# A change to a kernel

A Trainium2 kernel in raw Bass. Each change is traced through the code before it is run; then its result is given, and at the end why.

## The inputs

From the reference program:

~~~python
D_MODEL = 1024
BATCH = 1
SEQ = 512
DEPTH = 2
MLA_HEADS = 8
MLA_NOPE_DIM = 128
MLA_ROPE_DIM = 64
MLA_V_DIM = 128
MLA_Q_RANK = 384
MLA_KV_RANK = 256
ROPE_THETA = 10000.0
SWA_Q_HEADS = 16
SWA_KV_HEADS = 4
SWA_HEAD_DIM = 64
WINDOW = 128
REL_BUCKETS = 32
REL_MAX_DIST = 128
D_FF = 4 * D_MODEL
BLOCK = 128
LN_EPS = 1e-5
RMS_EPS = 1e-6
DEPTH_2 = 1
CHUNK = 64
Q_BLOCK = 128
EPS = 1e-6
MLSTM_HEADS = 4
MLSTM_HD = D_MODEL // MLSTM_HEADS
MLSTM_W = MLSTM_HEADS * MLSTM_HD
CONV_K = 4
DIFF_HEADS = 8
DIFF_HD = D_MODEL // (2 * DIFF_HEADS)
DIFF_W = DIFF_HEADS * 2 * DIFF_HD
RET_HEADS = 4
RET_HD = D_MODEL // RET_HEADS
RET_W = RET_HEADS * RET_HD
FFN_HIDDEN = -(-8 * D_MODEL // (3 * 256)) * 256
IN_SIZES = (MLSTM_W, MLSTM_W, MLSTM_W, MLSTM_W, MLSTM_HEADS, MLSTM_HEADS,
            DIFF_W, DIFF_W, DIFF_W,
            RET_W, RET_W, RET_W, RET_W,
            3 * D_MODEL)
N_IN = sum(IN_SIZES)
_drawn_inputs = setup_inputs
def setup_inputs(seed=0):
    out = dict(first_inputs(seed))
    for name, value in second_inputs(seed + 1).items():
        if name != "x":
            out[name + "_2"] = value
    return out
def setup_inputs(seed=0):
    import zlib
    import numpy as np
    out = dict(_drawn_inputs(seed))
    spreads = {}
    factors = {'mla_g_q': 8.0,
     'mla_g_kv': 8.0,
     'swa_sinks': 8.0,
     'rel_bias': 2.801,
     'diff_lambda_2': 4.661}
    for name, (base, spread) in spreads.items():
        noise = np.random.default_rng([zlib.crc32(name.encode()), seed]).standard_normal(out[name].shape)
        drawn = base * np.exp(spread * noise) if base else spread * noise
        out[name] = __import__('jax').numpy.asarray(drawn.astype(out[name].dtype))
    for name, factor in factors.items():
        out[name] = (out[name] * factor).astype(out[name].dtype)
    return out
~~~

## The kernel

This version passes the check below. Parts that the changes do not touch are left out, as marked.

~~~python
import numpy as np
from contextlib import ExitStack
P = 128
S = 512
T = S // P
D = 1024
KD = D // P
CH = 2048
MLA_HEADS, NOPE, ROPE, VDIM, QR, KVR = 8, 128, 64, 128, 384, 256
SWA_KV, SWA_DH, WINDOW, BUCKETS = 4, 64, 128, 32
SWA_G = 4
D_FF = 4 * D
# ... lines 13 to 15 left out
LN_EPS, RMS_EPS = 1e-5, 1e-6
MLA_SCALE = (NOPE + ROPE) ** -0.5
BIG = float(2.0 ** 100)
DIFF_SCALE = 64 ** -0.5
LAM_INIT = 0.2
# ... lines 21 to 27 stand in the diff
    ("ot", 0, 1, 2, 2, 0, 0),
    ("wo1", 4, 3, 2, 2, 2, 0),
    ("mlp1", 32, 8, 32, 0, 8, 16),
    ("pre", 0, 1, 2, 2, 0, 0),
# ... lines 32 to 34 left out
    ("ret", 16, 8, 32, 8, 4, 8),
# ... lines 36 to 43 left out
BASE, _at = {}, [0] * 6
for _name, *_n in PLAN:
    BASE[_name] = tuple(_at)
# ... lines 47 to 82 left out
class Tally:
    def __init__(self, sem):
        self.sem, self.base, self.k, self.i, self.per = sem, 0, 0, 0, 0
    def enter(self, i, per):
        self.base, self.k, self.i, self.per = self.base + self.k, 0, i, per
    def leave(self, n):
        assert self.k == self.per, (self.k, self.per)
        self.base, self.k, self.i, self.per = self.base + n * self.per, 0, 0, 0
# ... lines 91 to 96 left out
def build(nc, a, out):
# ... lines 98 to 100 left out
    ALU, ACT, AX = mybir.AluOpType, mybir.ActivationFunctionType, mybir.AxisListType
    ds = bass.ds
    ctx = ExitStack()
    def sb(name, shape, dt=F32):
        return ctx.enter_context(nc.sbuf_tensor(name, shape, dt))
    def sem(name):
        return ctx.enter_context(nc.semaphore(name))
    X = sb("X", [P, T, D])
    Y = sb("Y", [P, T, D])
    XH, XL = sb("XH", [P, KD, S], F32R), sb("XL", [P, KD, S], F32R)
    YH, YL = sb("YH", [P, KD, S], F32R), sb("YL", [P, KD, S], F32R)
    RAW = [sb(f"RAW{s}", [P, CH]) for s in range(2)]
    WH = [sb(f"WH{s}", [P, CH], F32R) for s in range(2)]
    WL = [sb(f"WL{s}", [P, CH], F32R) for s in range(2)]
    GB = sb("GB", [P, 2, D])
    ident, identR = sb("ident", [P, P]), sb("identR", [P, P], F32R)
    ones = sb("ones", [P, P])
    causalR, futureR = sb("causalR", [P, P], F32R), sb("futureR", [P, P], F32R)
# ... lines 119 to 123 left out
    scr = nc.dram_tensor("toeplitz", (16, P, 3 * P), F32, kind="Internal").ap()
    A = [ctx.enter_context(nc.psum_tensor(f"A{t}", [P, S], F32)) for t in range(4)]
    B = [ctx.enter_context(nc.psum_tensor(f"B{m}", [P, S], F32)) for m in range(2)]
    C = [ctx.enter_context(nc.psum_tensor(f"C{m}", [P, S], F32)) for m in range(2)]
    def cut(at, *shape):
        n = int(np.prod(shape))
        assert at + n <= 10240
        v = ar[:, at:at + n]
        if len(shape) == 2:
            v = v.rearrange("p (a b) -> p a b", a=shape[0])
        if len(shape) == 3:
            v = v.rearrange("p (a b c) -> p a b c", a=shape[0], b=shape[1])
        return v
    def grid(t, k, n, at=0):
        return t[:, at:at + k * n].rearrange("p (k n) -> p k n", k=k)
    def f32(ap):
        return ap.bitcast(F32)
    def tok(t):
        return slice(t * P, (t + 1) * P)
# ... lines 143 to 148 left out
    hi_ready, lo_ready = sem("hi_ready"), sem("lo_ready")
    chunk_done = sem("chunk_done")
    tok_done = sem("tok_done")
    feat_done = sem("feat_done")
    a_free = [sem(f"a_free{t}") for t in range(4)]
    b_free = [sem(f"b_free{m}") for m in range(2)]
    c_free = [sem(f"c_free{m}") for m in range(2)]
# ... lines 156 to 162 left out
    def s_(name):
        if name not in stage_sems:
            stage_sems[name] = sem(name)
        return stage_sems[name]
# ... lines 167 to 172 left out
    def norm(name, t):
        return T * NORMS.index(name) + t
    mlp_squared, mlp_hi, mlp_lo = sem("mlp_squared"), sem("mlp_hi"), sem("mlp_lo")
    def mlp_tile(name, n):
# ... lines 177 to 182 stand in the diff
    def eight_banks(a, b, c, a_first):
        four = [(A[t], a_free[t], a) for t in range(4)]
        rest = [(B[m], b_free[m], b // 2) for m in range(2)] + [(C[m], c_free[m], (c + 1 - m) // 2) for m in range(2)]
        return four + rest if a_first else rest + four
    def banks_of(name):
        phase, a, b, first = {"xt": ("xt", 0, 0, True), "ln0": ("wo0", 2, 0, False), "ln1": ("mlp0", 8, 32, False),
                              "ot": ("ot", 0, 0, True), "ln2": ("wo1", 2, 0, False), "pre": ("pre", 0, 0, False),
                              "yt": ("yt", 0, 0, True), "post": ("wout", 2, 0, False)}[name]
        _, ra, rb, n0, _, _ = BASE[phase]
# ... lines 192 to 196 left out
    def wait_tok(e, t, g, c):
        if t < 3:
            e.wait_ge(tok_done, 3 * g + t + 1)
        else:
            e.wait_ge(chunk_done, c + 1)
    def wait_feat(e, m, f, c):
        if m == 0:
            e.wait_ge(feat_done, f + 1)
        else:
            e.wait_ge(chunk_done, c + 1)
    cosT, sinT = xtmp[:, 0, :], xtmp[:, 1, :]
# ... lines 208 to 215 stand in the diff
    W_B, W_S, W_PT = cut(5120, 2, 4, 256), cut(7168, 2, 4, 256), cut(9216, 2, S)
    G_I, G_F, G_T, G_L = cut(0, S), cut(512, S), cut(1024, S), cut(1536, S)
    G_B, G_U, G_EM, G_0, G_M = cut(2048, S), cut(2560, S), cut(3072, S), cut(3584, S), cut(9232, S)
    L_Q, L_K, L_V, L_A = cut(0, 2, S), cut(1024, 2, S), cut(2048, T, 258), cut(3080, T, S)
    L_H, L_O, L_M = cut(5128, T, 256), cut(6152, T, 256), cut(7176, S)
    L_PRE, L_ACC, DECAY = cut(7688, 2, 516), cut(8720, S), cut(7176, 4, S)
    F_V, F_Q, F_K, F_A = cut(0, T, D), cut(4096, 2, S), cut(5120, 2, S), cut(6144, 2, S)
    F_P = [cut(7168, 2, S), GB[:, 0, :].rearrange("p (e n) -> p e n", e=2)]
    F_PT, F_H, ALIBI = cut(8192, T, S), xtmp[:, 0, :], xtmp[:, 1, :]
    F_O = GB[:, 1, :].rearrange("p (e n) -> p e n", e=2)
    DIFF_STEPS, HEADS = 32, 8
# ... lines 227 to 230 left out
    NM, SUM, RINV = 76, 84, 92
    W_MAX, W_NEG, W_SUM, W_ES, W_DEN, W_INV, NEGSINK, LAM = 100, 108, 116, 124, 132, 140, 148, 164
    NEGHALF, EPSILON = 168, 172
    U_COL, EM_COL, H_DEN, H_INV, H_SS, H_R, SLOPE = 192, 208, 224, 228, 232, 236, 240
    def stat(at, n=1):
        return st[:, at:at + n]
# ... lines 237 to 239 left out
    def _(sp):
        def load_x(t):
            sp.dma_start(X[:, t, :], a["x"][0, tok(t), :]).then_inc(x_in[t], 16)
        sp.dma_start(ident[:], a["c_ident"]).then_inc(ident_in, 16)
        def load(c, s, *pieces, more=None):
            if not isinstance(c, int) or c >= 2:
                sp.wait_ge(lo_ready, c - 1)
            for dst, src in pieces[:-1]:
                sp.dma_start(dst, src).then_inc(more or raw_more[s], 16)
            dst, src = pieces[-1]
            sp.dma_start(dst, src).then_inc(raw_in[s], 16)
        def rows(w):
            return w.rearrange("(k p) n -> p k n", p=P)
        def load_tokens(c0, w, halves=2):
# ... lines 254 to 266 left out
        for kh in range(2):
# ... lines 268 to 270 left out
        for kh in range(2):
            g, w, r0 = grid(RAW[kh], 4, 512), w_in[:, 4 * kh:4 * kh + 4, :], QR + KVR
            half = ROPE // 2
            load(2 + kh, slot(2 + kh),
                 (g[:, :, 256:320], w[:, :, r0:r0 + ROPE]), (g[:, :, 320:384], w[:, :, r0:r0 + ROPE]),
                 *[(g[:, :, 384 + half * q:384 + half * q + half],
                    w[:, :, r0 + half * (1 - q % 2):r0 + half * (1 - q % 2) + half]) for q in range(4)],
                 (g[:, :, 0:KVR], w[:, :, QR:QR + KVR]))
        c0 = BASE["pair"][0]
# ... lines 280 to 296 stand in the diff
        for j, src in enumerate((w_kv[:, :, 0:256], w_q[:, :, 0:256], w_kv[:, :, 256:512],
                                 w_q[:, :, 256:512], w_q[:, :, 512:768], w_q[:, :, 768:1024])):
            load(c0 + j, slot(c0 + j), (grid(RAW[slot(c0 + j)], 8, 256), src))
        load_tokens(BASE["wo1"][0], a["swa_w_o"][0])
        load_mlp(BASE["mlp1"][0], a["mlp_w_up"][1], a["mlp_w_down"][1])
        w = rows(a["w_in_2"][0])
        OFF = dict(mq=0, mk=D, mv=2 * D, mo=3 * D, gate_if=4 * D, dq=4 * D + 8, dk=5 * D + 8, dv=6 * D + 8,
                   rq=7 * D + 8, rk=8 * D + 8, rv=9 * D + 8, rg=10 * D + 8, gates=11 * D + 8)
        c0 = BASE["if"][0]
# ... lines 306 to 317 left out
        def load_mix(c0, n, w_o):
            for h in range(2):
                for kh in range(2):
                    c = c0 + 4 * h + kh
                    at = OFF["gates"] + n * D + 512 * h
# ... lines 323 to 331 left out
        c0 = BASE["diff"][0]
# ... lines 333 to 337 left out
        for n in range(2):
            c, at = c0 + HEADS + n, OFF["gates"] + D + 256 * n
            load(c, slot(c), (grid(RAW[slot(c)], 8, 256), w[:, :, at:at + 256]))
        c0, w_o = BASE["mix2"][0], rows(a["w_diff_out_2"][0])
        for n, (src, at) in enumerate(((w_o, 0), (w, OFF["gates"] + D + 512), (w_o, 512))):
# ... lines 343 to 346 left out
        c0, w_up, w_down = BASE["ffn"][0], rows(a["w_ffn_in_2"][0]), rows(a["w_ffn_out_2"][0])
# ... lines 348 to 364 left out
    def _(pe):
        def mm(dst, l, r, first, last):
            return nc.tensor.matmul(dst, l, r, start=first, stop=last)
        def mm3(dst, lh, ll, rh, rl, first, last):
            mm(dst, lh, rh, first, False)
            mm(dst, lh, rl, False, False)
            return mm(dst, ll, rh, False, last)
        def tokens(c, s, xh, xl, k0, nk, n, rnd, first=True, last=True, ready=None):
            pe.wait_ge(lo_ready, c + 1)
            wh, wl = grid(WH[s], nk, n), grid(WL[s], nk, n)
            for t in range(T):
                if first:
                    pe.wait_ge(a_free[t], rnd)
                for j in range(nk):
                    k = k0 + j
                    if ready and t == 0:
                        ready(k)
                    m = mm3(A[t][:, 0:n], xh[:, k, tok(t)], xl[:, k, tok(t)], wh[:, j, :], wl[:, j, :],
                            first and j == 0, last and j == nk - 1)
                if t == T - 1:
                    m.then_inc(chunk_done, 1)
                elif last:
                    m.then_inc(tok_done, 1)
        def tokens_full(c0, r0, xh, xl, ready=None):
# ... lines 389 to 392 left out
        def features(c, s, xh, xl, use, use1=None, ready=None):
            pe.wait_ge(lo_ready, c + 1)
            wh, wl = grid(WH[s], KD, 256), grid(WL[s], KD, 256)
# ... lines 396 to 408 left out
        def transposed_tiles(name, src, done):
            banks = banks_of(name)
# ... lines 411 to 421 left out
        def ready_of(name):
            banks = banks_of(name)
# ... lines 424 to 429 left out
        _, ra, rb, n0, _, _ = BASE["in"]
        for kh in range(2):
            tokens(kh, slot(kh), XH, XL, 4 * kh, 4, QR, ra, kh == 0, kh == 1, ready_of("xt"))
        for kh in range(2):
            c, s = 2 + kh, slot(2 + kh)
            pe.wait_ge(lo_ready, c + 1)
            wh, wl = grid(WH[s], 4, 512), grid(WL[s], 4, 512)
# ... lines 437 to 445 left out
            for m in range(2):
# ... lines 447 to 449 left out
                if m == 1:
                    r.then_inc(chunk_done, 1)
# ... lines 452 to 458 left out
        mm(C[(n0 + 1) % 2][0:16, 0:3 * P], RELB, ONEHOT, True, True).then_inc(s_("vec_t"), 1)
        for k in range(5):
            u = n0 + 2 + k
            pe.wait_ge(c_free[u % 2], u // 2)
            for t in range(T):
                pe.wait_ge(a_free[t], ra + (1 if k < 3 else 2))
                r = nc.tensor.transpose(C[u % 2][:, tok(t)], C_N[:, t, tok(k)], ident[:])
            r.then_inc(s_("in_t"), 1)
        c_all_free(pe, n0 + 7)
        pe.wait_ge(masks_done, 1)
# ... lines 469 to 526 stand in the diff
            c0, ra, rb, _, _, _ = BASE[name]
            with pe.Fori(0, 4) as i:
                c = c0 + 8 * i
                for j in range(4):
                    features(c + j, slot(c0 + j), XH, XL, rb // 2 + 4 * i + j, None, None if j else ready_of(before))
# ... lines 532 to 538 left out
        c0, ra, rb, n0, _, _ = BASE["swa"]
# ... lines 540 to 543 left out
        def query_part(p):
            g, m, half = 1 + p // 4, p // 2 % 2, p % 2
            c = c0 + 2 + g
            wh, wl = grid(WH[slot(c)], KD, 256), grid(WL[slot(c)], KD, 256)
            if p % 4 == 0:
                pe.wait_ge(lo_ready, c + 1)
# ... lines 550 to 555 left out
            if half:
                r.then_inc(chunk_done if m else feat_done, 1)
        def block_scores(j):
# ... lines 559 to 567 left out
            for q in range(2):
                for e in range(2):
                    rows = slice(64 * e, 64 * e + 64)
# ... lines 571 to 614 left out
        c0, _, rb, n0, _, _ = BASE["if"]
        s = slot(c0)
        pe.wait_ge(lo_ready, c0 + 1)
        wh, wl = grid(WH[s], KD, 256), grid(WL[s], KD, 256)
# ... lines 619 to 661 left out
        c0, ra, rb, n0, _, _ = BASE["ml"]
# ... lines 663 to 701 left out
        c0, ra, rb, n0, _, _ = BASE["ret"]
# ... lines 703 to 718 left out
        c0, ra, rb, n0, _, _ = BASE["diff"]
# ... lines 720 to 811 left out
        c0, ra, _, n0, _, _ = BASE["mix2"]
        for b in range(2):
            pe.wait_ge(c_free[b], (n0 - b) // 2)
# ... lines 815 to 818 left out
        for kh in range(2):
            tokens(c0 + 2 + kh, slot(c0 + 2 + kh), XH, XL, 4 * kh, 4, 512, ra + 1, kh == 0, kh == 1)
        for kh in range(2):
# ... lines 822 to 826 left out
        c, ra, rb, _, _, _ = BASE["ffn"]
        use, done = rb // 2, 0
        for n, tiles in enumerate((8, 8, 6)):
# ... lines 830 to 833 left out
            for h in range(2):
                for kh in range(2):
                    nk = min(4, tiles - 4 * kh)
                    pe.wait_ge(s_("ffn_y"), done - tiles + 4 * kh + nk)
# ... lines 838 to 840 left out
    def _(act):
        def split(c, per=0, i=0, more=None):
            if c >= CHUNKS:
                return
            s = slot(c)
            act.wait_ge(raw_in[s], 16 * (c // 2 + 1) + i * (16 * (per // 2)))
            if more is not None:
# ... lines 848 to 854 stand in the diff
        def hi_transposed(name, dst, g=None, b=None):
            for k, (bank, _, _) in enumerate(banks_of(name)):
                act.wait_ge(turned, turn(name, k + 1))
                if b is not None:
                    x = nc.scalar.activation(dst[:, k, :], bank[:], ACT.Identity, bias=vec[:, b + k:b + k + 1])
                else:
                    x = copy(dst[:, k, :], bank[:], 1.0 if g is None else vec[:, g + k:g + k + 1])
                x.then_inc(turned_hi, 1)
        act.wait_ge(ident_in, 16)
        copy(identR[:], ident[:]).then_inc(masks_done, 1)
# ... lines 865 to 867 left out
        split(2, more=16 * 6)
        act.wait_ge(s_("st_zero"), 1)
        def latents(n, wait, at, width):
            for t in range(T):
                wait(t)
                nc.scalar.activation(C_N[:, t, at:at + width], A[t][:, 0:width], ACT.Square, scale=width ** -0.5,
                                     accum_out=stat(SS + 4 * n + t)).then_inc(s_("in_ss"), 1)
            for t in range(T):
                act.wait_ge(s_("in_r"), 4 * n + t + 1)
                nc.scalar.activation(C_N[:, t, at:at + width], A[t][:, 0:width], ACT.Copy,
# ... lines 878 to 884 stand in the diff
        act.wait_ge(consts_done, 1)
        for k in range(5):
            act.wait_ge(s_("in_t"), k + 1)
            g = (GQ + k) if k < 3 else (GKV + k - 3)
# ... lines 889 to 927 stand in the diff
        def normalize(name, t):
            act.wait_ge(norm_root, norm(name, t + 1))
            nc.scalar.activation(Y[:, t, :], Y[:, t, :], ACT.Identity, scale=stat(RS + t),
                                 bias=stat(NMR + t)).then_inc(norm_scaled, 1)
        splits(BASE["wo0"][0] + 1, 3)
# ... lines 933 to 935 left out
        def mlp(name):
            c0, _, _, _, _, f0 = BASE[name]
            with act.Fori(0, 4) as i:
                for j in range(4):
                    split(c0 + j + 1, 8, i)
                    for m in range(2):
                        if m == 0:
                            act.wait_ge(feat_done, f0 + j + 1 + i * 4)
                        else:
                            act.wait_ge(chunk_done, c0 + j + 1 + i * 8)
                        nc.scalar.activation(R_T[:, m, :], B[m][:], ACT.Relu).then_inc(b_free[m], 1)
                        act.wait_ge(mlp_squared, mlp_tile(name, 0) + 8 * i + 2 * j + m + 1)
                        copy(YH[:, 2 * j + m, :], SQ_T[:, m, :]).then_inc(mlp_hi, 1)
# ... lines 949 to 954 left out
        c0, _, _, _, g0, f0 = BASE["swa"]
        split(c0 + 1)
        for m in range(2):
            wait_feat(act, m, f0, c0)
            copy(W_KG[0:64, 2 * m, :], B[m][0:64, :])
            copy(W_KG[64:128, 2 * m + 1, :], B[m][64:128, :]).then_inc(b_free[m], 1)
        split(c0 + 2)
        def query(g, m):
            act.wait_ge(feat_done, f0 + 2 + g) if m == 0 else act.wait_ge(chunk_done, c0 + (2 if g == 0 else 3 + g))
# ... lines 964 to 966 left out
        for t in range(T):
            wait_tok(act, t, g0, c0 + 2)
            copy(W_V[:, t, :], A[t][:, 0:256]).then_inc(a_free[t], 1)
        def block_exp(j):
            w, z = (2 * P if j % T else P), j % 2
            act.wait_ge(s_("swa_m"), j + 1)
            for h in range(4):
                nc.scalar.activation(W_S[:, z, h, 0:w], W_S[:, z, h, 0:w], ACT.Exp, bias=stat(W_NEG + 4 * z + h),
                                     accum_out=stat(W_SUM + 4 * z + h))
# ... lines 976 to 996 left out
        def mean_square(name, t):
            act.wait_ge(s_(name + "_x"), t + 1)
            nc.scalar.activation(Y[:, t, :], X[:, t, :], ACT.Square, scale=D ** -0.5,
                                 accum_out=stat(H_SS + t)).then_inc(s_(name + "_ss"), 1)
        def over_root(name, t):
            act.wait_ge(s_(name + "_r"), t + 1)
            copy(Y[:, t, :], X[:, t, :], stat(H_R + t)).then_inc(s_(name + "_n"), 1)
# ... lines 1004 to 1015 left out
        nc.scalar.activation(G_L, G_T, ACT.Exp, scale=-1.0).then_inc(s_("if_e"), 1)
        split(BASE["ml"][0] + 1)
        act.wait_ge(s_("if_e"), 1)
        nc.scalar.activation(G_L, G_L, ACT.Ln, bias=1.0).then_inc(s_("if_l"), 1)
        c0, ra, rb, n0, g0, f0 = BASE["ml"]
        def head_rms(name, i, inv):
            for t in range(T):
# ... lines 1023 to 1025 left out
                else:
                    act.wait_ge(s_(name + "_o"), T * i + t + 1)
                    copy(L_H[:, t, :], B[t % 2][:, 0:256]).then_inc(b_free[t % 2], 1)
                u = BASE[name][2] + 4 + t
                act.wait_ge(b_free[t % 2], u // 2 + 1 + i * 4)
                nc.scalar.activation(xtmp[:, t // 2, 256 * (t % 2):256 * (t % 2) + 256], L_H[:, t, :], ACT.Square, scale=256 ** -0.5,
                                     accum_out=stat(H_SS + t)).then_inc(s_(name + "_ss"), 1)
        def head_hi(name, i, n0):
            for m in range(2):
                act.wait_ge(s_(name + "_t"), 2 * i + m + 1)
                copy(YH[:, ds(i * 2 + m, 1), :].rearrange("p a n -> p (a n)"), C[(n0 + m) % 2][:]).then_inc(s_(name + "_hi"), 1)
        def head_tokens(i, func):
            for t in range(T):
                if t < 3:
                    act.wait_ge(tok_done, 3 * g0 + t + 1 + i * 3)
                else:
                    act.wait_ge(chunk_done, c0 + 4 + i * 4)
                copy(L_V[:, t, 0:256], A[t][:, 0:256])
# ... lines 1044 to 1050 stand in the diff
        def before_conv(i, j):
            for m in range(2):
                if m == 0:
                    act.wait_ge(feat_done, f0 + j + 1 + i * 2)
                else:
                    act.wait_ge(chunk_done, c0 + j + 1 + i * 4)
                copy(L_PRE[:, m, 3:3 + S], B[m][:]).then_inc(b_free[m], 1)
# ... lines 1058 to 1061 left out
        def mlstm_head(i, ahead):
# ... lines 1063 to 1067 left out
            for j in range(T):
                n = S - j * P
                act.wait_ge(s_("ml_w"), T * i + j + 1)
                nc.scalar.activation(L_A[:, j, 0:n], A[j][:, 0:n], ACT.Exp, scale=-1.0,
                                     bias=st[:, ds(i + (U_COL + 4 * j), 1)]).then_inc(a_free[j], 1)
# ... lines 1073 to 1083 left out
        nc.scalar.activation(G_EM, G_EM, ACT.Exp, scale=-1.0).then_inc(s_("if_g"), 1)
# ... lines 1085 to 1090 left out
        def mix(name, split_to):
            c0, _, _, _, g0, _ = BASE[name]
# ... lines 1093 to 1102 left out
        c0, ra, rb, n0, g0, f0 = BASE["ret"]
# ... lines 1104 to 1131 left out
        c0, _, _, _, g0, _ = BASE["dv"]
# ... lines 1133 to 1141 left out
        c0, ra, rb, n0, _, f0 = BASE["diff"]
# ... lines 1143 to 1202 left out
        c0, ra, _, _, g0, _ = BASE["mix2"]
# ... lines 1204 to 1216 left out
        c0, ra, _, _, g0, _ = BASE["wout"]
        def product_out(h, t):
            wait_tok(act, t, g0 + h, c0 + 2 * h + 1)
            nc.scalar.activation(SQUARES[:, t, 512 * h:512 * h + 512], A[t][:], ACT.Square, scale=D ** -0.5,
                                 accum_out=stat(SS + 4 * h + t))
            copy(Y[:, t, 512 * h:512 * h + 512], A[t][:]).then_inc(a_free[t], 1)
# ... lines 1223 to 1230 left out
        c, ra, rb, _, _, f0 = BASE["ffn"]
        use = rb // 2
        for n, tiles in enumerate((8, 8, 6)):
            with act.Fori(0, tiles // 2) as i:
                split(c + 1, 2, i)
                for m in range(2):
                    if m == 0:
                        act.wait_ge(feat_done, f0 + 1 + i * 2)
                    else:
                        act.wait_ge(chunk_done, c + 1 + i * 2)
                    nc.scalar.activation(SILU_T[:, m, :], B[m][:], ACT.Silu).then_inc(b_free[m], 1)
                split(c + 2, 2, i)
                for m in range(2):
                    act.wait_ge(b_free[m], use + 2 + i * 2)
                    copy(YH[:, ds(i * 2 + m, 1), :].rearrange("p a n -> p (a n)"), PROD_T[:, m, :]).then_inc(s_("ffn_hi"), 1)
# ... lines 1246 to 1249 left out
        for h in range(2):
            for t in range(T):
                act.wait_ge(a_free[t], ra + 5 + h)
                nc.scalar.activation(SQUARES[:, t, 512 * h:512 * h + 512], Y[:, t, 512 * h:512 * h + 512], ACT.Square,
                                     scale=D ** -0.5, accum_out=stat(SS + 4 * h + t)).then_inc(s_("fin_ss"), 1)
    @block.vector
    def _(dve):
        step = Tally(dve_step)
        tt, stt, ts = nc.vector.tensor_tensor, nc.vector.scalar_tensor_tensor, nc.vector.tensor_scalar
        def then(x):
            step.then(dve, x)
        def split(c, per=0, i=0):
            if c >= CHUNKS:
# ... lines 1263 to 1269 stand in the diff
                dve.wait_ge(turned_hi, turn(name, k + 1))
                if g is None and b is None:
                    x = tt(lo[:, k, :], bank[:], f32(hi[:, k, :]), ALU.subtract)
                else:
                    at, op = (g, ALU.mult) if b is None else (b, ALU.add)
                    x = stt(lo[:, k, :], bank[:], vec[:, at + k:at + k + 1], f32(hi[:, k, :]), op, ALU.subtract)
# ... lines 1276 to 1292 left out
        nc.vector.tensor_reduce(stat(LAM, 2), LAMP_T, AX.X, ALU.add).then_inc(s_("lam_dot"), 1)
# ... lines 1294 to 1296 left out
        _, _, rb, n0, _, _ = BASE["in"]
        for m, table in enumerate((cosT, sinT)):
            if m == 0:
                dve.wait_ge(s_("in_kv"), 5)
            else:
                dve.wait_ge(chunk_done, 4)
# ... lines 1303 to 1306 left out
        tt(M_KR, M_T[:, 0, :], M_T[:, 1, :], ALU.add).then_inc(s_("kr_ready"), 1)
        dve.wait_ge(s_("vec_t"), 2)
        then(nc.vector.tensor_copy(vec[:, 0:CONV], C[n0 % 2][:, 0:CONV]))
        nc.vector.tensor_copy(vec[:, CONV:CONV + 64], C[n0 % 2][:, P:P + 64]).then_inc(c_free[n0 % 2], 1)
        tt(HEADS_T, C[(n0 + 1) % 2][0:16, 0:3 * P], WINDOW_T, ALU.add).then_inc(c_free[(n0 + 1) % 2], 1)
        ts(vec[:, SUBLN:SUBLN + 1], vec[:, SUBLN:SUBLN + 1], 1.0 - LAM_INIT, None, ALU.mult).then_inc(consts_done, 1)
        for k in range(5):
            u = (n0 + 2 + k) % 2
            g = (GQ + k) if k < 3 else (GKV + k - 3)
# ... lines 1316 to 1364 stand in the diff
            then(half_moments(t, 1))
            nc.vector.bn_aggr(stat(MV + 2 * t, 2), stat(ST6 + 12 * t, 12)).then_inc(norm_stats, 1)
        def gain(ln, n, t):
            dve.wait_ge(norm_scaled, norm(ln, t + 1))
            if t == 0:
                dve.wait_ge(gb_in, 32 * n + 32)
            x = tt(Y[:, t, :], Y[:, t, :], GB[:, 0, :], ALU.mult)
            if n < 3:
                x.then_inc(s_(ln + "_g"), 1)
            else:
                then(x)
                tt(X[:, t, :], Y[:, t, :], GB[:, 1, :], ALU.add).then_inc(s_("pre_x"), 1)
# ... lines 1377 to 1382 left out
        def residual(name, ln, n):
            c0, ra, _, _, g0, _ = BASE[name]
            for h in range(2):
# ... lines 1386 to 1388 left out
                for t in range(T):
                    wait_tok(dve, t, g0 + h, c0 + 2 * h + 1)
                    stt(Y[:, t, 512 * h:512 * h + 512], X[:, t, 512 * h:512 * h + 512], ALPHA, A[t][:], ALU.mult, ALU.add).then_inc(a_free[t], 1)
# ... lines 1392 to 1399 left out
        def mlp(name, before, ln, n):
            c0, ra, rb, _, g0, f0 = BASE[name]
# ... lines 1402 to 1433 left out
        c0, ra, rb, n0, _, f0 = BASE["swa"]
# ... lines 1435 to 1490 left out
        c0, _, _, _, _, f0 = BASE["if"]
# ... lines 1492 to 1518 left out
        c0, ra, rb, n0, _, f0 = BASE["ml"]
# ... lines 1520 to 1555 left out
        for m, at in enumerate((U_COL, EM_COL)):
# ... lines 1557 to 1584 left out
        c0, ra, rb, n0, _, f0 = BASE["ret"]
# ... lines 1586 to 1611 left out
        c0 = BASE["dv"][0]
        for c in range(c0, c0 + 4):
            split(c + 1)
        c0, ra, rb, n0, _, f0 = BASE["diff"]
# ... lines 1616 to 1669 left out
        c0, ra, _, _, g0, _ = BASE["mix2"]
# ... lines 1671 to 1687 left out
        c0 = BASE["wout"][0]
# ... lines 1689 to 1699 left out
        c, ra, rb, _, g0, f0 = BASE["ffn"]
# ... lines 1701 to 1732 left out
        step = Tally(pool_step)
        tt, ts = nc.gpsimd.tensor_tensor, nc.gpsimd.tensor_scalar
# ... lines 1735 to 1738 left out
        for at, value in ((NEGHALF, -0.5), (EPSILON, RMS_EPS)):
# ... lines 1740 to 1756 left out
        for at, n in ((NG0, 0), (NG2, 2)):
# ... lines 1758 to 1763 left out
        for at, n, m, src in vectors:
# ... lines 1765 to 1847 left out
        ra = BASE["wout"][1]
# ... lines 1849 to 1872 left out
~~~

## The check

Each version is built for the chip and then run in the instruction-level simulator with its race detector on. The run must end, and the outputs must be finite and agree with the reference within bounds. A version can fail by a data race, a semaphore race, a deadlock, NaN or inf, wrong values, a read of memory that it has not written, or a refusal by the build. The simulator fills memory that was never written with NaN and refuses most reads of bytes that still belong to an earlier tile.

## Change 1, to the kernel above

~~~diff
--- before.py
+++ after.py
@@ -21,7 +21,7 @@
 PLAN = [
     ("xt", 0, 1, 2, 2, 0, 0),
     ("in", 4, 2, 2, 7, 1, 0),
-    ("pair", 8, 12, 32, 32, 4, 0),
+    ("pair", 8, 8, 0, 32, 0, 0),
     ("wo0", 4, 3, 2, 2, 2, 0),
     ("mlp0", 32, 9, 34, 2, 8, 16),
     ("swa", 6, 9, 4, 32, 1, 5),
@@ -177,6 +177,9 @@
         return (0 if name == "mlp0" else 32) + n
     def slot(c):
         return c % 2
+    def columns(c):
+        p = c - BASE["pair"][0] if isinstance(c, int) else -1
+        return 4 * QR if isinstance(c, int) and c < 2 else 512 if 0 <= p < 8 and p % 2 else CH
     def c_all_free(pe, n):
         pe.wait_ge(c_free[0], (n + 1) // 2)
         pe.wait_ge(c_free[1], n // 2)
@@ -208,8 +211,12 @@
     RELB, ONEHOT, WINDOW_T, HEADS_T = (ar[0:32, 4300:4316], ar[0:32, 4320:4704], ar[0:16, 4704:5088], Y[0:16, T - 1, 0:3 * P])
     CAUSAL_T, FUTURE_T, SINK_T, LAMB_T = cut(5500, P), cut(5628, P), cut(5760, 16), cut(5780, 4, 64)
     ROWS_T, LAMP_T = cut(4000, 2, P), cut(6040, 2, 64)
-    M_QN, M_KN, M_QR, M_V = cut(0, 2, S), cut(1024, 2, S), cut(2048, S), cut(2560, T, 256)
-    M_P, M_PT, M_T, M_KR = cut(3584, 2, 1280), cut(6144, T, S), cut(8192, 2, S), cut(9216, S)
+    M_QN, M_KN = [cut(1024 * z, 2, S) for z in range(2)], [cut(2048 + 1024 * z, 2, S) for z in range(2)]
+    M_QR, M_P = [cut(4096 + 512 * z, S) for z in range(2)], [cut(5120 + 1024 * z, 2, S) for z in range(2)]
+    M_V = [Y[:, z, :].rearrange("p (t n) -> p t n", t=T) for z in range(2)]
+    M_PT = Y[:, 2, :].rearrange("p (h n) -> p h n", h=2)
+    M_T, M_KR = cut(8192, 2, S), cut(9216, S)
+    PAIRS, PAIR_STEPS, PAIR_UNITS = 4, 16, 8
     C_N = cut(0, T, QR + KVR)
     R_T, SQ_T = cut(0, 2, S), cut(1024, 2, S)
     W_V, W_Q, W_KG = cut(0, T, 256), cut(1024, 2, 2, S), cut(3072, SWA_KV, S)
@@ -280,17 +287,17 @@
         w_uv = a["mla_w_uv"][0].rearrange("(k p) h v -> p k (h v)", p=P)
         w_uk = a["mla_w_uk"][0].rearrange("(k p) h v -> p k (h v)", p=P)
         w_uq = a["mla_w_uq"][0].rearrange("(k p) h v -> p k (h v)", p=P)
-        with sp.Fori(0, 4) as i:
+        with sp.Fori(0, PAIRS) as i:
             s = slot(c0)
-            load(c0 + 2 * i, s, (grid(RAW[s], 2, 256), w_uv[:, :, ds(i * 256, 256)]))
-            s = slot(c0 + 1)
             g, hw, half = grid(RAW[s], 3, 512), NOPE + ROPE, ROPE // 2
-            load(c0 + 1 + 2 * i, s,
+            load(c0 + 2 * i, s,
                  *[(g[:, :, 128 * h:128 * h + 128], w_uq[:, :, ds(i * (2 * hw) + hw * h, NOPE)]) for h in range(2)],
                  *[(g[:, :, 256 + 64 * h:256 + 64 * h + 64], w_uq[:, :, ds(i * (2 * hw) + hw * h + NOPE, ROPE)]) for h in range(2)],
                  *[(g[:, :, 384 + 64 * h + half * q:384 + 64 * h + half * q + half],
                     w_uq[:, :, ds(i * (2 * hw) + hw * h + NOPE + half * (1 - q), half)]) for h in range(2) for q in range(2)],
                  (grid(RAW[s], 2, 256, 1536), w_uk[:, :, ds(i * 256, 256)]))
+            s = slot(c0 + 1)
+            load(c0 + 1 + 2 * i, s, (grid(RAW[s], 2, 256), w_uv[:, :, ds(i * 256, 256)]))
         load_tokens(BASE["wo0"][0], a["mla_w_o"][0])
         load_mlp(BASE["mlp0"][0], a["mlp_w_up"][0], a["mlp_w_down"][0])
         c0, w_kv, w_q = BASE["swa"][0], rows(a["kv_w_shared"]), rows(a["swa_w_q"][0])
@@ -469,58 +476,83 @@
         pe.wait_ge(consts_done, 1)
         c0, ra, rb, n0, _, _ = BASE["pair"]
         pe.wait_ge(s_("kr_ready"), 1)
-        with pe.Fori(0, 4) as i:
-            c = c0 + 2 * i
-            tokens(c, slot(c0), YH, YL, 3, 2, 256, ra + 3 * i)
-            s = slot(c0 + 1)
-            pe.wait_ge(lo_ready, c + 2)
-            qh, ql = grid(WH[s], 3, 512), grid(WL[s], 3, 512)
-            kh, kl = grid(WH[s], 2, 256, 1536), grid(WL[s], 2, 256, 1536)
-            for u, (wh, wl, at, x0, nk) in enumerate((
-                    (qh, ql, 0, 0, 3), (qh, ql, 128, 0, 3), (kh, kl, 0, 3, 2), (kh, kl, 128, 3, 2),
-                    (qh, ql, 256, 0, 3), (qh, ql, 384, 0, 3))):
-                b = u % 2
-                pe.wait_ge(b_free[b], (rb + u) // 2 + 4 * i)
+        for m in range(2):
+            pe.wait_ge(b_free[m], rb // 2)
+        def pair_unit(i, u):
+            c = c0 + 2 * i + (1 if u >= 6 else 0)
+            sl = slot(c)
+            if u in (0, 6):
+                pe.wait_ge(lo_ready, c + 1)
+            pe.wait_ge(s_("pair_u"), PAIR_UNITS * i + u)
+            if u >= 6:
+                wh, wl = grid(WH[sl], 2, 256), grid(WL[sl], 2, 256)
+                for x in range(2):
+                    t = 2 * (u - 6) + x
+                    for k in range(2):
+                        r = mm3(B[0][:, 256 * x:256 * x + 256], YH[:, 3 + k, tok(t)], YL[:, 3 + k, tok(t)],
+                                wh[:, k, :], wl[:, k, :], k == 0, k == 1)
+            else:
+                keys = u in (2, 3)
+                nk, x0 = (2, 3) if keys else (3, 0)
+                at = P * (u - 2) if keys else P * (u if u < 2 else u - 2)
+                wh, wl = (grid(w[sl], 2, 256, 1536) if keys else grid(w[sl], 3, 512) for w in (WH, WL))
                 for k in range(nk):
-                    r = mm3(B[b][:], wh[:, k, at:at + P], wl[:, k, at:at + P], YH[:, x0 + k, :], YL[:, x0 + k, :], k == 0, k == nk - 1)
-                r.then_inc(chunk_done if u == 5 else s_("pair_f"), 1)
-            for b in range(2):
-                pe.wait_ge(b_free[b], rb // 2 + 4 * i + 2)
-            def without_position(h, q):
-                n = (q + 1) * P
-                pe.wait_ge(a_free[q], ra + 3 * i + 1 + h)
-                mm(A[q][:, 0:n], M_QN[:, h, tok(q)], M_KN[:, h, 0:n], True, False)
-                mm(A[q][:, n - P:n], identR[:], causalR[:], False, False)
-            def with_position(h, q):
-                n, rows = (q + 1) * P, slice(64 * h, 64 * h + 64)
-                mm(A[q][:, 0:n], M_QR[rows, tok(q)], M_KR[rows, 0:n], False, True).then_inc(s_("pair_s"), 1)
-            for q in range(T):
-                without_position(0, q)
-            pe.wait_ge(s_("qr_ready"), i + 1)
-            for q in range(T):
-                with_position(0, q)
-            for q in range(T):
-                without_position(1, q)
-                with_position(1, q)
+                    r = mm3(B[0][:], wh[:, k, at:at + P], wl[:, k, at:at + P], YH[:, x0 + k, :], YL[:, x0 + k, :], k == 0, k == nk - 1)
+            r.then_inc(s_("pair_f"), 1)
+        def pair_scores(j):
+            i, q, z = j // T, j % T, (j // T) % 2
+            n = (q + 1) * P
+            if q == 0:
+                pe.wait_ge(s_("pair_u"), PAIR_UNITS * i + 6)
+                pe.wait_ge(s_("qr_ready"), i + 1)
+            banks = [2 * (j % 2) + h for h in range(2)]
             for h in range(2):
-                for q in range(T):
-                    u = n0 + 4 * h + q
-                    pe.wait_ge(c_free[u % 2], u // 2 + 4 * i)
-                    pe.wait_ge(s_("pair_p"), 8 * i + 4 * h + q + 1)
-                    for k in range(q + 1):
-                        at = q * (q + 1) // 2 * P + k * P
-                        r = nc.tensor.transpose(C[u % 2][:, tok(k)], M_P[:, h, at:at + P], ident[:])
-                    r.then_inc(s_("pair_t"), 1)
-                for b in range(2):
-                    pe.wait_ge(c_free[b], (n0 + 4 * h + 4 + 1 - b) // 2 + 4 * i)
-                pe.wait_ge(b_free[h], rb // 2 + 4 * i + 3)
-                for k in range(T):
-                    r = mm(B[h][:, k * P:S], M_V[:, k, tok(h)], M_PT[:, k, k * P:S], k == 0, k == T - 1)
-                r.then_inc(s_("pair_o"), 1)
+                pe.wait_ge(a_free[banks[h]], ra + j // 2)
+                mm(A[banks[h]][:, 0:n], M_QN[z][:, h, tok(q)], M_KN[z][:, h, 0:n], True, False)
+                mm(A[banks[h]][:, n - P:n], identR[:], causalR[:], False, False)
+            for h in range(2):
+                rows = slice(64 * h, 64 * h + 64)
+                mm(A[banks[h]][:, 0:n], M_QR[z][rows, tok(q)], M_KR[rows, 0:n], False, True).then_inc(s_("pair_s"), 1)
+        def pair_weights(j):
+            q = j % T
+            for h in range(2):
+                u = n0 + 2 * j + h
+                pe.wait_ge(c_free[u % 2], u // 2)
+                pe.wait_ge(s_("pair_p"), 2 * j + h + 1)
+                for k in range(q + 1):
+                    r = nc.tensor.transpose(C[u % 2][:, tok(k)], M_P[j % 2][:, h, tok(k)], ident[:])
+                r.then_inc(s_("pair_t"), 1)
+        def pair_values(j):
+            i, q = j // T, j % T
+            if q == 0:
+                pe.wait_ge(s_("pair_u"), PAIR_UNITS * (i + 1))
+            pe.wait_ge(s_("pair_lo"), j)
+            for h in range(2):
+                u = n0 + 2 * j + h
+                pe.wait_ge(c_free[u % 2], u // 2 + 1)
+                for k in range(q + 1):
+                    r = mm(B[1][:, tok(h)], M_V[i % 2][:, k, tok(h)], M_PT[:, h, tok(k)], k == 0, k == q)
+            r.then_inc(s_("pair_o"), 1)
+        for u in range(PAIR_UNITS):
+            pair_unit(0, u)
+        for x in range(2):
+            pair_scores(x)
+            for u in (2 * x, 2 * x + 1):
+                pair_unit(1, u)
+        for j in range(PAIR_STEPS):
+            pair_weights(j)
+            if j + 2 < PAIR_STEPS:
+                pair_scores(j + 2)
+            i, u = (j + 6) // T, 2 * ((j + 2) % T)
+            if i < PAIRS:
+                pair_unit(i, u)
+            pair_values(j)
+            if i < PAIRS:
+                pair_unit(i, u + 1)
+        pe.wait_ge(s_("pair_lo"), PAIR_STEPS)
         def b_all_free(n):
             pe.wait_ge(b_free[0], (n + 1) // 2)
             pe.wait_ge(b_free[1], n // 2)
-        b_all_free(BASE["wo0"][2])
         tokens_full(BASE["wo0"][0], BASE["wo0"][1], XH, XL)
         transposed_tiles("ln0", Y, lambda t: (s_("ln0_g"), t + 1))
         def mlp(name, before):
@@ -848,7 +880,7 @@
                 act.wait_ge(raw_more[s], more)
             if c >= 2:
                 act.wait_ge(chunk_done, c - 1 + i * per)
-            n = 4 * QR if c < 2 else CH
+            n = columns(c)
             nc.scalar.activation(WH[s][:, 0:n], RAW[s][:, 0:n], ACT.Copy).then_inc(hi_ready, 1)
         def copy(dst, src, scale=1.0):
             return nc.scalar.activation(dst, src, ACT.Copy, scale=scale)
@@ -878,7 +910,7 @@
                                      scale=stat(RS + 4 * n + t)).then_inc(a_free[t], 1)
         latents(0, lambda t: wait_tok(act, t, 0, 1), 0, QR)
         split(3, more=16 * 6)
-        split(4)
+        split(4, more=16 * 6 + 128)
         act.wait_ge(s_("lam_dot"), 1)
         nc.scalar.activation(stat(LAM, 2), stat(LAM, 2), ACT.Exp).then_inc(s_("lam_exp"), 1)
         latents(1, lambda t: act.wait_ge(s_("in_kv"), t + 1), QR, KVR)
@@ -889,39 +921,52 @@
             nc.scalar.activation(YH[:, k, :], C[(BASE["in"][3] + 2 + k) % 2][:], ACT.Copy,
                                  scale=vec[:, g:g + 1]).then_inc(s_("in_hi"), 1)
         c0, ra, rb, n0, g0, _ = BASE["pair"]
-        def pair(i, ahead):
-            for t in range(T):
-                if t < 3:
-                    act.wait_ge(tok_done, 3 * g0 + t + 1 + i * 3)
-                else:
-                    act.wait_ge(chunk_done, c0 + 1 + i * 2)
-                copy(M_V[:, t, :], A[t][:, 0:256]).then_inc(a_free[t], 1)
-            split(c0 + 2, 2, i)
-            act.wait_ge(s_("pair_f"), 5 * i + 1)
-            copy(M_QN[:, 0, :], B[0][:]).then_inc(b_free[0], 1)
-            act.wait_ge(s_("pair_f"), 5 * i + 3)
-            copy(M_KN[:, 0, :], B[0][:], MLA_SCALE).then_inc(b_free[0], 1)
+        def pair_unit(i, u):
+            act.wait_ge(s_("pair_f"), PAIR_UNITS * i + u + 1)
+            if u == 6:
+                x = copy(M_V[i % 2][:, 0:2, :], B[0][:].rearrange("p (t n) -> p t n", t=2))
+            else:
+                x = copy((M_QN, M_KN)[u // 2][i % 2][:, 0, :], B[0][:], 1.0 if u == 0 else MLA_SCALE)
+            x.then_inc(s_("pair_u"), 1)
+        def pair_exp(j):
+            q = j % T
+            n = (q + 1) * P
             for h in range(2):
-                for q in range(T):
-                    n, at = (q + 1) * P, q * (q + 1) // 2 * P
-                    act.wait_ge(s_("pair_m"), 8 * i + 4 * h + q + 1)
-                    nc.scalar.activation(M_P[:, h, at:at + n], A[q][:, 0:n], ACT.Exp, bias=stat(NM + 4 * h + q),
-                                         accum_out=stat(SUM + 4 * h + q)).then_inc(a_free[q], 1)
-            for h in range(2):
-                for q in range(T):
-                    u = (n0 + 4 * h + q) % 2
-                    act.wait_ge(s_("pair_t"), 8 * i + 4 * h + q + 1)
-                    copy(M_PT[:, 0:q + 1, tok(q)], C[u][:, 0:(q + 1) * P].rearrange("p (k n) -> p k n", n=P)).then_inc(c_free[u], 1)
-                if h == 0 and ahead:
-                    split(c0 + 3, 2, i, more=16 * 6 + 256 + i * 128)
-                elif h == 0:
-                    split(BASE["wo0"][0] + 1)
-                act.wait_ge(s_("pair_o"), 2 * i + h + 1)
-                copy(XH[:, ds(i * 2 + h, 1), :].rearrange("p a n -> p (a n)"), B[h][:]).then_inc(s_("pair_hi"), 1)
-        split(c0 + 1, more=16 * 6 + 128)
-        with act.Fori(0, 3) as i:
-            pair(i, True)
-        pair(3, False)
+                if j >= 2:
+                    act.wait_ge(s_("pair_t"), 2 * (j - 2) + h + 1)
+                act.wait_ge(s_("pair_m"), 2 * j + h + 1)
+                nc.scalar.activation(M_P[j % 2][:, h, 0:n], A[2 * (j % 2) + h][:, 0:n], ACT.Exp, bias=stat(NM + 4 * h + q),
+                                     accum_out=stat(SUM + 4 * h + q)).then_inc(a_free[2 * (j % 2) + h], 1)
+        def pair_weights(j):
+            u, n = n0 + 2 * j, (j % T + 1) * P
+            act.wait_ge(s_("pair_t"), 2 * j + 1)
+            copy(M_PT[:, 0, 0:n], C[u % 2][:, 0:n]).then_inc(c_free[u % 2], 1)
+        def pair_hi(j):
+            i, q = j // T, j % T
+            act.wait_ge(s_("pair_o"), j + 1)
+            copy(XH[:, 2 * i:2 * i + 2, tok(q)], B[1][:, 0:256].rearrange("p (h n) -> p h n", h=2)).then_inc(s_("pair_hi"), 1)
+        pair_unit(0, 0)
+        split(c0 + 1)
+        pair_unit(0, 2)
+        pair_unit(0, 6)
+        split(c0 + 2, more=16 * 6 + 256)
+        pair_exp(0)
+        pair_unit(1, 0)
+        split(c0 + 3)
+        pair_exp(1)
+        pair_unit(1, 2)
+        for j in range(PAIR_STEPS):
+            i, u = (j + 6) // T, 2 * ((j + 2) % T)
+            pair_weights(j)
+            if j + 2 < PAIR_STEPS:
+                pair_exp(j + 2)
+            if i < PAIRS and u != 4:
+                pair_unit(i, u)
+            pair_hi(j)
+            if j in (1, 5):
+                split(c0 + 4 + j // 2, more=16 * 6 + 384 + 128 * (j // T))
+            elif j in (2, 6, 9, 10):
+                split(c0 + (5 + (j // T) * 2 if j < 9 else j - 1))
         def splits(c0, n):
             for c in range(c0, c0 + n):
                 split(c + 1)
@@ -1044,7 +1089,7 @@
                 nc.scalar.activation(L_O[:, t, :], A[t][:, 256:512], func).then_inc(a_free[t], 1)
         def pairs_in(name, kh):
             s = slot(BASE[name][0] + 2 + kh)
-            return 16 * (6 + (32 if s == slot(BASE["pair"][0] + 1) else 0) + (4 if name == "ret" else 0))
+            return 16 * (6 + (32 if s == slot(BASE["pair"][0]) else 0) + (4 if name == "ret" else 0))
         def split_pair(name, kh, i, ahead):
             split(c0 + 2 + kh + (4 if ahead else 0), 4, i, more=pairs_in(name, kh) + 16 + (16 if ahead else 0) + i * 16)
         act.wait_ge(s_("ml_zero"), 1)
@@ -1263,7 +1308,7 @@
                 return
             s = slot(c)
             dve.wait_ge(hi_ready, c + 1 + i * per)
-            n = 4 * QR if c < 2 else CH
+            n = columns(c)
             tt(WL[s][:, 0:n], RAW[s][:, 0:n], f32(WH[s][:, 0:n]), ALU.subtract).then_inc(lo_ready, 1)
         def lo_transposed(name, hi, lo, g=None, b=None):
             for k, (bank, free, _) in enumerate(banks_of(name)):
@@ -1316,49 +1361,68 @@
             dve.wait_ge(s_("in_hi"), k + 1)
             stt(YL[:, k, :], C[u][:], vec[:, g:g + 1], f32(YH[:, k, :]), ALU.mult, ALU.subtract).then_inc(c_free[u], 1)
         c0, ra, rb, n0, _, _ = BASE["pair"]
-        def pair(i, ahead):
-            split(c0 + 2, 2, i)
-            dve.wait_ge(s_("pair_f"), 5 * i + 2)
-            nc.vector.tensor_copy(M_QN[:, 1, :], B[1][:]).then_inc(b_free[1], 1)
-            dve.wait_ge(s_("pair_f"), 5 * i + 4)
-            ts(M_KN[:, 1, :], B[1][:], MLA_SCALE, None, ALU.mult).then_inc(b_free[1], 1)
-            dve.wait_ge(s_("pair_f"), 5 * i + 5)
-            tt(M_T[:, 0, :], B[0][:], cosT, ALU.mult).then_inc(b_free[0], 1)
-            dve.wait_ge(chunk_done, c0 + 2 + 2 * i)
-            tt(M_T[:, 1, :], B[1][:], sinT, ALU.mult).then_inc(b_free[1], 1)
-            for m in range(2):
-                dve.wait_ge(b_free[m], rb // 2 + 3 + 4 * i)
-            tt(M_QR, M_T[:, 0, :], M_T[:, 1, :], ALU.add).then_inc(s_("qr_ready"), 1)
-            def row_max(h, q):
-                dve.wait_ge(s_("pair_s"), 8 * i + 4 * h + q + 1)
-                nc.vector.tensor_reduce(stat(NM + 4 * h + q), A[q][:, 0:(q + 1) * P], AX.X, ALU.max,
+        def pair_unit(i, u):
+            dve.wait_ge(s_("pair_f"), PAIR_UNITS * i + u + 1)
+            if u == 7:
+                x = nc.vector.tensor_copy(M_V[i % 2][:, 2:4, :], B[0][:].rearrange("p (t n) -> p t n", t=2))
+            elif u == 1:
+                x = nc.vector.tensor_copy(M_QN[i % 2][:, 1, :], B[0][:])
+            elif u == 3:
+                x = ts(M_KN[i % 2][:, 1, :], B[0][:], MLA_SCALE, None, ALU.mult)
+            else:
+                x = tt(M_T[:, u - 4, :], B[0][:], (cosT, sinT)[u - 4], ALU.mult)
+            x.then_inc(s_("pair_u"), 1)
+            if u == 5:
+                dve.wait_ge(s_("pair_u"), PAIR_UNITS * i + 6)
+                tt(M_QR[i % 2], M_T[:, 0, :], M_T[:, 1, :], ALU.add).then_inc(s_("qr_ready"), 1)
+        def pair_max(j):
+            q = j % T
+            for h in range(2):
+                dve.wait_ge(s_("pair_s"), 2 * j + h + 1)
+                nc.vector.tensor_reduce(stat(NM + 4 * h + q), A[2 * (j % 2) + h][:, 0:(q + 1) * P], AX.X, ALU.max,
                                         negate=True).then_inc(s_("pair_m"), 1)
-            def normalized(h, q):
-                n, at = (q + 1) * P, q * (q + 1) // 2 * P
-                dve.wait_ge(a_free[q], ra + 2 + h + 3 * i)
+        def pair_normal(j):
+            q = j % T
+            n = (q + 1) * P
+            for h in range(2):
+                dve.wait_ge(a_free[2 * (j % 2) + h], ra + j // 2 + 1)
                 then(nc.vector.reciprocal(stat(RINV + 4 * h + q), stat(SUM + 4 * h + q)))
-                ts(M_P[:, h, at:at + n], M_P[:, h, at:at + n], stat(RINV + 4 * h + q), None, ALU.mult).then_inc(s_("pair_p"), 1)
-            for q in range(T):
-                row_max(0, q)
-            for q in range(T):
-                normalized(0, q)
-                row_max(1, q)
-            for q in range(T):
-                normalized(1, q)
-            if ahead:
-                split(c0 + 3, 2, i)
-            else:
-                split(BASE["wo0"][0] + 1)
-            for h in range(2):
-                dve.wait_ge(s_("pair_hi"), 2 * i + h + 1)
-                tt(XL[:, ds(i * 2 + h, 1), :].rearrange("p a n -> p (a n)"), B[h][:],
-                   f32(XH[:, ds(i * 2 + h, 1), :]).rearrange("p a n -> p (a n)"), ALU.subtract).then_inc(b_free[h], 1)
+                ts(M_P[j % 2][:, h, 0:n], M_P[j % 2][:, h, 0:n], stat(RINV + 4 * h + q), None, ALU.mult).then_inc(s_("pair_p"), 1)
+        def pair_weights(j):
+            u, n = n0 + 2 * j + 1, (j % T + 1) * P
+            dve.wait_ge(s_("pair_t"), 2 * j + 2)
+            nc.vector.tensor_copy(M_PT[:, 1, 0:n], C[u % 2][:, 0:n]).then_inc(c_free[u % 2], 1)
+        def pair_lo(j):
+            i, q = j // T, j % T
+            dve.wait_ge(s_("pair_hi"), j + 1)
+            tt(XL[:, 2 * i:2 * i + 2, tok(q)], B[1][:, 0:256].rearrange("p (h n) -> p h n", h=2),
+               f32(XH[:, 2 * i:2 * i + 2, tok(q)]), ALU.subtract).then_inc(s_("pair_lo"), 1)
         split(c0 + 1)
-        with dve.Fori(0, 3) as i:
-            step.enter(i, 8)
-            pair(i, True)
-        step.leave(3)
-        pair(3, False)
+        for u in (1, 3, 4, 5, 7):
+            pair_unit(0, u)
+        split(c0 + 2)
+        pair_max(0)
+        pair_unit(1, 1)
+        split(c0 + 3)
+        pair_max(1)
+        pair_unit(1, 3)
+        pair_normal(0)
+        for j in range(PAIR_STEPS):
+            i, u = (j + 6) // T, 2 * ((j + 2) % T)
+            if j + 1 < PAIR_STEPS:
+                pair_normal(j + 1)
+            pair_weights(j)
+            if j + 2 < PAIR_STEPS:
+                pair_max(j + 2)
+            if i < PAIRS and u == 4:
+                pair_unit(i, u)
+            pair_lo(j)
+            if i < PAIRS:
+                pair_unit(i, u + 1)
+            if j in (1, 5):
+                split(c0 + 4 + j // 2)
+            elif j in (2, 6, 9, 10):
+                split(c0 + (5 + (j // T) * 2 if j < 9 else j - 1))
         def half_moments(t, h):
             return nc.vector.bn_stats(stat(ST6 + 12 * t + 6 * h, 6), Y[:, t, 512 * h:512 * h + 512])
         def moments(ln, t):
~~~

### Trace

1. The diff, hunk by hunk.
- PLAN: "pair" goes from (8, 12, 32, 32, 4, 0) to (8, 8, 0, 32, 0, 0): chunks, A uses, B uses, C uses, token groups, feature groups.
- `columns(c)`: split width of 1536, 512 or 2048 columns.
- Layout: M_QN, M_KN, M_QR and M_P double-buffered in `ar`; M_V and M_PT moved into Y[:, 0..2, :]; M_T and M_KR stay in place.
- SP: the chunk order within a pair swaps, so q/uk is even and uv is odd.
- PE: Fori replaced by unrolled `pair_unit`, `pair_scores`, `pair_weights`, `pair_values`; semaphores pair_f, pair_u, pair_s, pair_p, pair_t, pair_o, pair_lo.
- ACT: split width, `split(4, more=...)`, a new pair schedule, `pairs_in` parity.
- DVE: split width and a new pair schedule.

2. PLAN counts. ACT's `pair_exp` does `.then_inc(a_free[2 * (j % 2) + h], 1)`. Over j=0..15 each of the four banks gets 8, which matches the 8. C uses are u = n0+2j+h, 32 in all, half by ACT and half by DVE, which matches 32. The B units use pair_u and pair_lo instead of b_free, so 0 is consistent. tok_done is no longer incremented, so 0 token groups is consistent. The chunk column still says 8, so later phases begin at c0+8 = 12 and assume chunk_done has risen by 8.

3. Base of the chunk count. "xt" has 0 chunks and "in" has 4, so BASE["pair"][0] = 4. The tokens calls for kh=0,1 and the `if m == 1: r.then_inc(chunk_done, 1)` blocks for chunks 2 and 3 bring chunk_done to 4; DVE's `dve.wait_ge(chunk_done, 4)` agrees.

4. Layout. The largest offset is M_KR at 9216+512 = 9728, under 10240. M_P ends at 5120+2048 = 7168, below M_T at 8192. M_V fills Y slices 0 and 1 (4×256 = 1024 each), M_PT fills slice 2 (2×512), and HEADS_T sits in slice 3, so the Y views do not overlap. M_QR[0] at 4096..4608 covers RELB at 4300; RELB is read by the matmul that increments vec_t, and DVE passes `dve.wait_ge(s_("vec_t"), 2)` before writing M_QR. Closed for RELB. The readers of CAUSAL_T and SINK_T are left out.

5. Split widths. Chunk 4 (p=0) is 2048: q is 3×512 = 1536 and uk 512 more. Chunk 5 (p=1) is 512 = 2×256 for uv. Unit 6 reads grid(WH, 2, 256), the same 512. Nothing unwritten is read.

6. raw_more. Each pair's q/uk load has 2+2+4 = 8 pieces before the last, 128 per pair. Chunk 4 is in slot 0. `split(4, more=16 * 6 + 128)` takes the six earlier pieces of slot 0 (chunk 2) plus 8. Chunk 6 expects 96+256, chunk 8 (j=1) 96+384, chunk 10 (j=5) 96+512. The counts close, and `pairs_in` follows the new parity.

7. Unit handshake on B[0]. PE waits `s_("pair_u") >= 8*i+u` before unit u; ACT drains u = 0, 2, 6 and DVE drains 1, 3, 4, 5, 7. Each unit has one drainer, and the drains are chained by pair_f and pair_u. Units 0 to 7 of pair 0 can run: they need lo_ready >= 5 at u=0 and lo_ready >= 6 at u=6.

8. Does split(5) run? ACT does `pair_unit(0, 0)` and then `split(c0 + 1)`: c=5, and the line `act.wait_ge(chunk_done, c - 1 + i * per)` waits for 4, which holds. DVE's `split(c0 + 1)` follows hi_ready >= 6, so lo_ready reaches 6. PE's u=6 proceeds.

9. Does split(6) run? After `pair_unit(0, 6)` ACT does `split(c0 + 2, more=16 * 6 + 256)`: c=6, slot 0. It needs the second pair's load, which SP issues after lo_ready >= 5, and that holds. It then needs chunk_done >= 6-1 = 5, meaning chunk 4 has been consumed. Which instruction raises chunk_done from 4 to 5?
- The old code had two sources per pair: `tokens(c, slot(c0), YH, YL, 3, 2, 256, ra + 3 * i)`, whose last tile does `m.then_inc(chunk_done, 1)`, and `r.then_inc(chunk_done if u == 5 else s_("pair_f"), 1)`. Both are removed.
- The new `pair_unit` ends with `r.then_inc(s_("pair_f"), 1)` for every u, including 5 and 7. `pair_scores` increments pair_s, `pair_weights` pair_t, `pair_values` pair_o. None touches chunk_done.
- `s_(name)` creates a semaphore per name, so pair_f is not an alias of chunk_done.
- The whole PE pair block stands in the diff, so no left-out line lies inside it. The ACT and DVE additions increment pair_u, pair_m, pair_p, pair_lo, qr_ready, a_free, c_free, pair_hi, hi_ready and lo_ready only.
So chunk_done stays at 4 throughout the pair block.

10. Can a later PE increment rescue it? After units 0..7 PE runs `pair_scores(0)`, which needs pair_u >= 6 and qr_ready >= 1; both arrive. Then `pair_unit(1, 0)` has c = 6 and waits `lo_ready >= 7`. lo_ready 7 is DVE's split(6), which waits hi_ready >= 7, which is ACT's split(6), which waits chunk_done >= 5. The next printed chunk_done increment on PE is in wo0's `tokens_full`, behind this wait in PE's own stream. The cycle is PE → DVE → ACT → PE. SP then stops as well: chunk 8's load waits lo_ready >= 7.

11. Was there a different source in the old code, perhaps in left-out Pool lines? The old increments gave exactly two per pair (8 in all), matching PLAN's 8 and DVE's removed wait `chunk_done >= c0 + 2 + 2 * i`, so PE alone supplied the count, and the diff edits no line on Pool.

12. Remaining places, briefly. `pair_scores` waits a_free at ra + j//2: j=2 needs ra+1, supplied by `pair_exp(0)`. M_P[j%2] is overwritten by `pair_exp(j)` after pair_t 2(j-2)+h+1. In `pair_values` the c_free waits cover both copies into M_PT, and `pair_lo >= j` frees B[1]. These orderings hold. New operands are legal: PSUM is read by ACT and DVE with one PSUM input each, and matmul outputs stay within one bank.

13. Weighing. Layout, counts and operands close. The missing chunk_done increment is certain on every schedule and is met early: ACT stalls at split(6), DVE at its hi_ready wait, PE at pair_unit(1, 0). No output is produced before that. The forecast is a deadlock.

Verdict before the run: it deadlocks (chance of passing: 3 in 100).

### Result

The version deadlocked.

~~~text
DeadlockException: Deadlock detected!
simulate(): machine quiescent with 35 timeline(s) still parked — deadlock:
  core 0 I-1067: parked on SemWait { wait: SyncWait { sync_type: semaphore, id: 105, ant_name: Some("lo_ready"), wait_mode: sem_ge_imm, wait_value: Some(7), wait_reg: None }, receive_overhead_ns: 12 }
  core 0 I-11096: parked on SemWait { wait: SyncWait { sync_type: semaphore, id: 104, ant_name: Some("hi_ready"), wait_mode: sem_ge_imm, wait_value: Some(7), wait_reg: None }, receive_overhead_ns: 7 }
  core 0 I-13984: parked on SemWait { wait: SyncWait { sync_type: semaphore, id: 132, ant_name: Some("norm_stats"), wait_mode: sem_ge_imm, wait_value: Some(1), wait_reg: None }, receive_overhead_ns: 35 }
[cut]
~~~

## Trying a fix

Steps 9 and 10 found it: I-1067 waits for lo_ready 7 and I-11096 for hi_ready 7, both due from split(6), whose chunk_done wait for 5 is never met. The norm_stats waiter is downstream; the rest is cut. Units 5 and 7 must signal chunk_done, and their DVE drains must wait there.

~~~diff
--- before.py
+++ after.py
@@ -499,5 +499,5 @@
                 for k in range(nk):
                     r = mm3(B[0][:], wh[:, k, at:at + P], wl[:, k, at:at + P], YH[:, x0 + k, :], YL[:, x0 + k, :], k == 0, k == nk - 1)
-            r.then_inc(s_("pair_f"), 1)
+            r.then_inc(chunk_done if u in (5, 7) else s_("pair_f"), 1)
         def pair_scores(j):
             i, q, z = j // T, j % T, (j // T) % 2
@@ -923,5 +923,5 @@
         c0, ra, rb, n0, g0, _ = BASE["pair"]
         def pair_unit(i, u):
-            act.wait_ge(s_("pair_f"), PAIR_UNITS * i + u + 1)
+            act.wait_ge(s_("pair_f"), 6 * i + min(u, 5) + 1)
             if u == 6:
                 x = copy(M_V[i % 2][:, 0:2, :], B[0][:].rearrange("p (t n) -> p t n", t=2))
@@ -1363,5 +1363,8 @@
         c0, ra, rb, n0, _, _ = BASE["pair"]
         def pair_unit(i, u):
-            dve.wait_ge(s_("pair_f"), PAIR_UNITS * i + u + 1)
+            if u in (5, 7):
+                dve.wait_ge(chunk_done, c0 + 2 * i + (1 if u == 5 else 2))
+            else:
+                dve.wait_ge(s_("pair_f"), 6 * i + u + 1)
             if u == 7:
                 x = nc.vector.tensor_copy(M_V[i % 2][:, 2:4, :], B[0][:].rearrange("p (t n) -> p t n", t=2))
~~~

Each pair now gives six pair_f increments and two of chunk_done, so the four pairs raise chunk_done from 4 to 12. Units 0 to 4 wait for 6i+u+1 and unit 6 for 6i+6. Every split from 6 to 13 finds its count supplied by an earlier PE unit. One increment per matmul is kept. The remaining risk is a fault in the new layout or in left-out lines that the deadlock hid. Chance of passing: 87 in 100.

The patched version passed the check.

The pass confirms that the three edited places cure the fault together; no run tested them singly, and the patched version was not run on a chip. No wait moves to a later matmul, so no overlap and no part of the change is given up, and the printed lines show no other place to mend. "must wait there" holds only because this patch takes `pair_f` off units 5 and 7.

## Why change 1 failed

By the code, a wait needs a count that its producers can reach without it. Before the change, the last matmuls of `tokens` and of unit 5 protected `split`: each raised `chunk_done`, two per pair, the 8 that PLAN still declares. A chip would hang too: the Trainium skill, page "Debugging Trainium Hangs", lists unsatisfiable semaphore waits as a cause of hangs.

The trace in hindsight. Steps 9 and 10 decided it, and both conclusions hold. One detail in step 9 is incomplete: its "only" list of ACT and DVE increments leaves out `dve_step`, the semaphore behind `then(...)` in `pair_normal`. That is not `chunk_done`, so the conclusion stands. Step 4 left the readers of CAUSAL_T and SINK_T open because their lines are left out; the patched version keeps the layout and passed, so the check found no fault there. Step 11 rested on the old counts for the unseen Pool lines. The trace named no second fault.

To carry over. When a rewritten phase replaces its increments with new semaphores, list every wait on the old semaphore that remains, here the `chunk_done` wait in `split`, which the rewritten phase itself calls. Then check that each wait gets its count only after the work that it protects, from increments that do not depend on that wait, and that the phase still raises the semaphore by the amount PLAN declares.
